# A change to a kernel

A Trainium2 kernel in Tile. Each change is traced through the code before it is run; then its result is given, and at the end why.

## The inputs

From the reference program:

~~~python
D_MODEL = 1024
BATCH = 1
SEQ = 512
DEPTH = 1
D_CONV = D_MODEL // 2
CONV_WIDTH = 31
GROUP_DIM = 64
N_HEADS = 8
N_KV_HEADS = 2
HEAD_DIM = 64
D_ATTN = N_HEADS * HEAD_DIM
D_KV = N_KV_HEADS * HEAD_DIM
WINDOW = 128
BLOCK = 128
D_IN = 2 * D_CONV + D_ATTN + 2 * D_KV
N_GROUPS = 4
EXPERTS_PER_GROUP = 8
N_EXPERTS = N_GROUPS * EXPERTS_PER_GROUP
TOP_K = 2
D_EXPERT = D_MODEL // 4
ALPHA = (2.0 * DEPTH) ** 0.25
BETA = (8.0 * DEPTH) ** -0.25
EPS = 1e-5
NEG_INF = -1e30
kernel_name = "hymba_conformer_swa_sink_hmoe_deepnorm_adaln"
_drawn_inputs = setup_inputs
def setup_inputs(seed: int = 0) -> dict:
    key = jax.random.key(seed)
    ks = jax.random.split(key, 32)
    L, D = DEPTH, D_MODEL
    nrm = lambda k, shp, s: jax.random.normal(k, shp, jnp.float32) * s
    col_scale = jnp.concatenate([
        jnp.full((2 * D_CONV,), BETA), jnp.ones((D_ATTN + D_KV,)), jnp.full((D_KV,), BETA)])
    return {
        "x": nrm(ks[0], (BATCH, SEQ, D), 1.0),
        "c": nrm(ks[1], (BATCH, D), 1.0),
        "w_ada": nrm(ks[2], (L, D, 6 * D), 0.5 * D ** -0.5),
        "b_ada": nrm(ks[3], (L, 6 * D), 0.02),
        "w_in": nrm(ks[4], (L, D, D_IN), D ** -0.5) * col_scale,
        "b_in": nrm(ks[5], (L, D_IN), 0.02),
        "conv_w": nrm(ks[6], (L, CONV_WIDTH, D_CONV), CONV_WIDTH ** -0.5),
        "conv_b": nrm(ks[7], (L, D_CONV), 0.02),
        "conv_ln_g": 1.0 + nrm(ks[8], (L, D_CONV), 0.02),
        "conv_ln_b": nrm(ks[9], (L, D_CONV), 0.02),
        "conv_out_g": 1.0 + nrm(ks[10], (L, D_CONV), 0.02),
        "sinks": nrm(ks[11], (L, N_HEADS), 0.5),
        "attn_out_g": 1.0 + nrm(ks[12], (L, D_ATTN), 0.02),
        "w_out": nrm(ks[13], (L, D_CONV + D_ATTN, D), (D_CONV + D_ATTN) ** -0.5 * BETA),
        "b_out": nrm(ks[14], (L, D), 0.02),
        "ln1_g": 1.0 + nrm(ks[15], (L, D), 0.02),
        "ln1_b": nrm(ks[16], (L, D), 0.02),
        "w_router_group": nrm(ks[17], (L, D, N_GROUPS), D ** -0.5),
        "b_router_group": nrm(ks[18], (L, N_GROUPS), 0.01),
        "w_router_expert": nrm(ks[19], (L, D, N_EXPERTS), D ** -0.5),
        "b_router_expert": nrm(ks[20], (L, N_EXPERTS), 0.01),
        "w_gate": nrm(ks[21], (L, N_EXPERTS, D, D_EXPERT), D ** -0.5 * BETA),
        "w_up": nrm(ks[22], (L, N_EXPERTS, D, D_EXPERT), D ** -0.5 * BETA),
        "w_down": nrm(ks[23], (L, N_EXPERTS, D_EXPERT, D), D_EXPERT ** -0.5 * BETA),
        "ln2_g": 1.0 + nrm(ks[24], (L, D), 0.02),
        "ln2_b": nrm(ks[25], (L, D), 0.02),
    }
def setup_inputs(seed=0):
    import zlib
    import numpy as np
    out = dict(_drawn_inputs(seed))
    spreads = {}
    factors = {'b_ada': 4.806,
     'b_in': 5.545,
     'conv_b': 7.882,
     'conv_ln_g': 8.0,
     'conv_ln_b': 8.0,
     'conv_out_g': 8.0,
     'sinks': 8.0,
     'attn_out_g': 8.0,
     'b_out': 8.0,
     'ln1_g': 2.848,
     'ln1_b': 2.85,
     'w_router_group': 4.556,
     'b_router_group': 8.0,
     'w_router_expert': 4.519,
     'b_router_expert': 8.0,
     'w_gate': 4.15,
     'w_up': 3.991,
     'w_down': 4.012,
     'ln2_g': 2.859,
     'ln2_b': 2.806}
    for name, (base, spread) in spreads.items():
        noise = np.random.default_rng([zlib.crc32(name.encode()), seed]).standard_normal(out[name].shape)
        drawn = base * np.exp(spread * noise) if base else spread * noise
        out[name] = __import__('jax').numpy.asarray(drawn.astype(out[name].dtype))
    for name, factor in factors.items():
        out[name] = (out[name] * factor).astype(out[name].dtype)
    return out
~~~

## The kernel

This version passes the check below. Parts that the changes do not touch are left out, as marked.

~~~python
from contextlib import ExitStack
import concourse.bass as bass
import concourse.tile as tile
from concourse import mybir
from concourse.masks import make_identity
from concourse._compat import with_exitstack
F32 = mybir.dt.float32
F32R = mybir.dt.float32r
BF = mybir.dt.bfloat16
I32 = mybir.dt.int32
U32 = mybir.dt.uint32
AF = mybir.ActivationFunctionType
ALU = mybir.AluOpType
ET = mybir.EngineType
AX = mybir.AxisListType
P = 128
SEQ = 512
D = 1024
NB = 4
KD = 8
NE = 32
FE = 256
DC = 512
TAPS = 31
ALPHA = 2.0 ** 0.25
EPS = 1e-5
BIGN = -1e30
NOSLOT = 4096.0
@with_exitstack
def hymba_block(ctx, tc, x, c, w_ada, b_ada, w_in, b_in, conv_w, conv_b, conv_ln_g, conv_ln_b,
# ... lines 31 to 37 left out
    def pool(name, bufs=1, **kw):
        return ctx.enter_context(tc.tile_pool(name=name, bufs=bufs, **kw))
# ... lines 40 to 44 left out
    ps = ps1.enter_context(tc.tile_pool(name="ps", bufs=1, space=bass.MemoryType.PSUM))
    mid = ExitStack()
    pm_ = mid.enter_context(tc.tile_pool(name="mid", bufs=1))
    p1 = ExitStack()
    ph = p1.enter_context(tc.tile_pool(name="ph", bufs=1, side="right"))
    pc1 = p1.enter_context(tc.tile_pool(name="cst1", bufs=1, side="right"))
    inp = ExitStack()
    pi = inp.enter_context(tc.tile_pool(name="inp", bufs=1, side="right"))
    def psA(name):
        return ps.tile([P, 512], F32, tag="A", name=name, bufs=4)
    def psB(name):
        return ps.tile([P, 512], F32, tag="B", name=name, bufs=2)
    def pstp(name):
        return ps.tile([P, 512], F32, tag="tp", name=name, bufs=2)
    def w4(name, dt=F32):
        return pr.tile([P, D], dt, tag="w4", name=name, bufs=4)
    def k2(name, dt=F32):
        return ph.tile([P, 512], dt, tag="k2", name=name, bufs=3)
    def bcast(ap, n):
        return bass.AP(tensor=ap.tensor, offset=ap.offset, ap=[[0, n]] + [list(a) for a in ap.ap])
    V, S, T, G = nc.vector, nc.scalar, nc.tensor, nc.gpsimd
    class Ring:
        def __init__(self, pl, n):
            self.pl, self.n, self.todo, self.out, self.end = pl, n, [], 0, 0
        def push(self, key, load):
            self.todo.append((key, load))
            self.pump()
        def pump(self):
            while self.todo and self.out < self.end + self.n:
                key, load = self.todo.pop(0)
                ck[key] = self.pl.tile([P, 2048], F32, tag="ck", name="ck_" + "_".join(map(str, key)))
                load(ck[key])
                self.out += 1
        def done(self, n=1):
            self.end += n
            self.pump()
    ck = {}
    RW, RS = Ring(ringW, NRW), Ring(ringS, NRS)
# ... lines 83 to 85 left out
    xacc = cst.tile([P, NB, D], F32, name="xacc")
# ... lines 87 to 93 left out
    small_loads = []
    def later_load(dst, src):
        small_loads.append((dst, src))
    def some(n):
        for _ in range(min(n, len(small_loads))):
            nc.sync.dma_start(*small_loads.pop(0))
    def stage_rows(key, src, n):
        r = nrow[0]
        rows[key] = r
        nrow[0] += n
        later_load(stg[r:r + n, :], src)
# ... lines 105 to 110 left out
    for key, src in (("bq", b_in[0, 1024:1536]), ("ag", attn_out_g[0])):
# ... lines 112 to 117 left out
    bm = pi.tile([P, 2, 512], F32, name="bm")
# ... lines 119 to 121 left out
    sinkb = pc1.tile([P, 8], F32, name="sinkb")
    later_load(sinkb, bcast(sinks[0], P))
    brb = pc1.tile([P, 40], F32, name="brb")
# ... lines 125 to 127 left out
    wr = pc1.tile([P, KD, 40], F32, name="wr")
# ... lines 129 to 131 left out
    l1g = cst.tile([P, KD], F32, name="l1g")
    later_load(l1g, ln1_g[0].rearrange("(p k) -> p k", k=KD))
    l1b = cst.tile([P, KD], F32, name="l1b")
    later_load(l1b, ln1_b[0].rearrange("(p k) -> p k", k=KD))
    def load_ada0(a, i):
        def go(t):
            src = w_ada[2 * i * P:2 * (i + 1) * P, 0:2048].rearrange("(kk p) (v h n) -> p kk v h n", kk=2, v=2, h=2)
            tv = t.rearrange("p (kk v n) -> p kk v n", kk=2, v=2)
            for kk in range(2):
                nc.sync.dma_start(tv[:, kk], src[:, kk, :, a, :])
        return go
    def load_in(c0, c1=None):
        def go(t):
            tv = t.rearrange("p (k c) -> p k c", k=KD)
            if c1 is None:
                nc.sync.dma_start(tv, w_in[:, c0:c0 + 256].rearrange("(k p) c -> p k c", p=P))
            else:
                for s, c_ in enumerate((c0, c1)):
                    nc.sync.dma_start(tv[:, :, s * P:(s + 1) * P], w_in[:, c_:c_ + P].rearrange("(k p) c -> p k c", p=P))
        return go
    def load_ada(s, k):
        return lambda t: nc.sync.dma_start(t, w_ada[k * P:(k + 1) * P, s * 2048:(s + 1) * 2048])
# ... lines 154 to 171 left out
    ident = cst.tile([P, P], F32, name="ident")
    make_identity(nc, ident)
    identb = pc1.tile([P, P], BF, name="identb")
    G.tensor_copy(identb, ident)
    sel = pc1.tile([P, 2], F32, name="sel")
    V.tensor_add(sel, ident[:, 0:64:32], ident[:, 64:128:32])
    bd = pc1.tile([P, P], F32, name="bd")
# ... lines 179 to 181 left out
    on512 = pc1.tile([P, P], F32, name="on512")
    V.memset(on512, 1.0 / DC)
    onesb = cst.tile([P, P], BF, name="onesb")
    V.memset(onesb, 1.0)
    triu = cst.tile([P, P], BF, name="triu")
    G.affine_select(out=triu, in_=onesb, pattern=[[1, P]], compare_op=ALU.is_gt, fill=0.0,
                    base=0, channel_multiplier=-1)
    maskf = k2("maskf")[:, 0:256]
    V.memset(maskf, 0.0)
    G.affine_select(out=maskf[:, 0:128], in_=maskf[:, 0:128], pattern=[[1, P]],
                    compare_op=ALU.is_gt, fill=BIGN, base=0, channel_multiplier=-1)
    G.affine_select(out=maskf[:, 128:256], in_=maskf[:, 128:256], pattern=[[-1, P]],
                    compare_op=ALU.is_ge, fill=BIGN, base=0, channel_multiplier=1)
    maskb = pc1.tile([P, 256], BF, name="maskb")
    G.tensor_copy(maskb, maskf)
    iota1 = cst.tile([P, 512], F32, name="iota1")
    G.iota(iota1, pattern=[[1, 512]], base=1, channel_multiplier=0, allow_small_or_imprecise_dtypes=True)
    iota0 = cst.tile([P, 32], F32, name="iota0")
    G.iota(iota0, pattern=[[1, 32]], base=0, channel_multiplier=0, allow_small_or_imprecise_dtypes=True)
    epst = cst.tile([P, 1], F32, name="epst")
    V.memset(epst, EPS)
    mhalf = cst.tile([P, 1], F32, name="mhalf")
    V.memset(mhalf, -0.5)
    s4 = cst.tile([P, NB, 2, 4], F32, name="s4")
# ... lines 206 to 210 left out
    colc = pc1.tile([P, 24], F32, name="colc")
    V.tensor_copy(colc, tp[:, 0:24])
    sil = pc1.tile([P, KD], F32, name="sil")
    S.activation(sil, colc[:, 0:KD], AF.Silu)
    crep = pc1.tile([P, KD, 32], F32, name="crep")
    V.tensor_copy(crep, sil[:, :, None].to_broadcast([P, KD, 32]))
    bsc1 = pc1.tile([P, KD], F32, name="bsc1")
    V.tensor_scalar(bsc1, colc[:, 16:24], 1.0, None, op0=ALU.add)
    col = pc1.tile([P, 64], F32, name="col")
    cw = pc1.tile([P, NB, 32], F32, name="cw")
    def C(key, i=0, n=1):
        r = rows[key] + i
        return col[:, r:r + n]
    def columns():
        tp = pstp("tp_stg")
        T.transpose(tp[:, 0:64], stg, ident[0:64, 0:64])
        V.tensor_copy(col, tp[:, 0:64])
        tp = pstp("tp_cw")
        for g in range(4):
            T.transpose(tp[:, g * 32:g * 32 + TAPS], cws[:, g * P:(g + 1) * P], ident[:TAPS, :TAPS])
        V.tensor_copy(cw[:, :, 0:TAPS], tp[:, :P].rearrange("p (g t) -> p g t", t=32)[:, :, 0:TAPS])
    xT = ph.tile([P, KD, SEQ], F32, tag="b16", name="xT", bufs=1)
    def x_t(k):
        tp = pstp("tp_x")
        for b in range(NB):
            T.transpose(tp[:, b * P:(b + 1) * P], xacc[:, b, k * P:(k + 1) * P], ident)
        (V.tensor_copy if k % 2 else S.copy)(xT[:, k, :], tp)
    def ada0(acc, a, i):
        t = ck["a0", a, i].rearrange("p (kk v n) -> p kk v n", kk=2, v=2)
        for kk in range(2):
            for v in range(2):
                j = 2 * kk + v
                T.matmul(acc[j * 32:(j + 1) * 32, :], crep[:, 2 * i + kk, :], t[:, kk, v, :], start=i == 0,
                         stop=i == 3, tile_position=(0, j * 32))
        RS.done()
    sh1 = pc1.tile([P, KD], F32, name="sh1")
    sc1 = pc1.tile([P, KD], F32, name="sc1")
    def finish0(acc, a):
        ms = k2("ms0")
        V.tensor_copy(ms, acc)
        pc = pstp("pc0")[:, 0:8]
        for q in range(4):
            T.matmul(pc[:, 2 * q:2 * q + 2], ms[:, q * P:(q + 1) * P], sel, start=True, stop=True)
        pv = pc.rearrange("p (q v) -> p v q", v=2)
        ks = slice(4 * a, 4 * a + 4)
        V.tensor_add(sc1[:, ks], pv[:, 1, :], bsc1[:, ks])
        V.tensor_add(sh1[:, ks], pv[:, 0, :], colc[:, 8 + 4 * a:12 + 4 * a])
    hh = pi.tile([P, KD, SEQ], F32R, name="hh")
    hl = pi.tile([P, KD, SEQ], F32R, name="hl")
    def h_hi(k):
        S.activation(hh[:, k, :], xT[:, k, :], AF.Identity, bias=sh1[:, k:k + 1], scale=sc1[:, k:k + 1])
    def h_lo(k):
        V.tensor_scalar(xT[:, k, :], xT[:, k, :], sc1[:, k:k + 1], sh1[:, k:k + 1], op0=ALU.mult, op1=ALU.add)
        V.tensor_sub(hl[:, k, :], xT[:, k, :], hh[:, k, :].bitcast(F32))
    vp = pm_.tile([P, 4, 30 + SEQ], F32, name="vp")
    V.memset(vp[:, :, 0:30], 0.0)
    kT = pm_.tile([P, SEQ], F32, name="kT")
    vt = pm_.tile([P, NB, P], F32, name="vt")
    units = []
    def src_u(g, half):
        return lambda: [ck["u", g].rearrange("p (k c) -> p k c", k=KD)[:, :, half * P:(half + 1) * P]]
    def src_q(j):
        return lambda: [ck["q", s].rearrange("p (k c) -> p k c", k=KD)[:, :, j * 64:(j + 1) * 64] for s in range(2)]
    def src_kv(half):
        return lambda: [ck["kv",].rearrange("p (k c) -> p k c", k=KD)[:, :, half * P:(half + 1) * P]]
    def split(u, a):
        srcs = units[u][1]()
        hi, lo = [pi.tile([P, 512], F32R, tag="w2", name=n, bufs=8).rearrange("p (k c) -> p k c", k=4)
                  for n in ("whi", "wlo")]
        w = P // len(srcs)
        for i, src in enumerate(srcs):
            cs = slice(i * w, (i + 1) * w)
            S.activation(hi[:, :, cs], src[:, 4 * a:4 * a + 4, :], AF.Copy)
            V.tensor_sub(lo[:, :, cs], src[:, 4 * a:4 * a + 4, :], hi[:, :, cs].bitcast(F32))
        return hi, lo
    def mm(acc, w, a):
        hi, lo = w
        for i, (l, r) in enumerate(((hi, hh), (lo, hh), (hi, hl))):
            for k in range(4):
                T.matmul(acc, l[:, k, :], r[:, 4 * a + k, :], start=a == 0 and i == 0 and k == 0,
                         stop=a == 1 and i == 2 and k == 3)
    vtaps, ptaps = [], []
    def conv_groups(gs):
        yps = {}
        def v(g, j):
            if j == 0:
                V.tensor_scalar(y[:, g, :], vp[:, g, 0:SEQ], cw[:, g, 0:1], C("cb", g), op0=ALU.mult, op1=ALU.add)
            else:
                V.scalar_tensor_tensor(y[:, g, :], vp[:, g, j:j + SEQ], cw[:, g, j:j + 1], y[:, g, :],
                                       op0=ALU.mult, op1=ALU.add)
        def p(g, j):
            if j == 1:
                yps[g] = pm_.tile([P, SEQ], F32, tag="yp", name="yp", bufs=2)
                S.activation(yps[g], vp[:, g, j:j + SEQ], AF.Copy, scale=cw[:, g, j:j + 1])
                return
            t = pm_.tile([P, SEQ], F32, tag="yt", name="yt", bufs=2)
            S.activation(t, vp[:, g, j:j + SEQ], AF.Copy, scale=cw[:, g, j:j + 1])
            G.tensor_tensor(yps[g], yps[g], t, op=ALU.add)
        def m(g):
            G.tensor_tensor(y[:, g, :], y[:, g, :], yps[g], op=ALU.add)
# ... lines 311 to 314 left out
    def fill(nv, np_):
        for lst, n in ((vtaps, nv), (ptaps, np_)):
            for _ in range(min(n, len(lst))):
                lst.pop(0)()
    held = {}
    def post_ua(g, acc):
        held[g] = acc
    def post_ub(g, acc):
        sg = pm_.tile([P, 512], F32, tag="sg", name="sg", bufs=2)
        S.activation(sg, acc, AF.Sigmoid, bias=C("bu", 4 + g))
        V.scalar_tensor_tensor(vp[:, g, 30:], held[g], C("bu", g), sg, op0=ALU.add, op1=ALU.mult)
        if g % 2:
            conv_groups((g - 1, g))
        RW.done()
    def post_q(j, acc):
        S.activation(qT[:, j, :], acc, AF.Identity, bias=C("bq", j))
        if j == 3:
            RW.done(2)
    def post_k(acc):
        S.activation(kT, acc, AF.Identity, bias=C("bkv", 0))
    def post_v(acc):
        vT = pm_.tile([P, 512], F32, tag="sg", name="vT", bufs=2)
        S.activation(vT, acc, AF.Identity, bias=C("bkv", 1))
        tp = pstp("tp_v")
        for b in range(NB):
            T.transpose(tp[:, b * P:(b + 1) * P], vT[:, b * P:(b + 1) * P], ident)
        V.tensor_copy(vt.rearrange("p b c -> p (b c)"), tp)
        RW.done()
# ... lines 343 to 349 left out
    modd = dram.tile([2, 4, 512], F32, name="modd")
    flat = modd.rearrange("s j n -> s (j n)")
# ... lines 352 to 367 left out
    def step(n):
        for _ in range(n):
            next(lat, None)
# ... lines 371 to 400 left out
    y = ph.tile([P, KD, SEQ], F32, tag="b16", name="y", bufs=1)
# ... lines 402 to 419 left out
    sh2 = cst.tile([P, KD], F32, name="sh2")
    sc2 = cst.tile([P, KD], F32, name="sc2")
# ... lines 422 to 425 left out
    pa_ = att.enter_context(tc.tile_pool(name="att", bufs=1, side="right", reuse_waits="tile"))
    def load_wo(o):
        def go(t):
            tv = t.rearrange("p (k c) -> p k c", k=2)
            if o < 2:
                nc.sync.dma_start(tv, w_out[o * 256:(o + 1) * 256, :].rearrange("(k p) c -> p k c", p=P))
            else:
                wv = w_out[512:1024, :].rearrange("(s j c) n -> s c j n", s=2, j=4)
                for s in range(2):
                    nc.sync.dma_start(tv[s * 64:(s + 1) * 64], wv[s][:, 2 * (o - 2):2 * (o - 1), :])
        return go
# ... lines 437 to 440 left out
    def exp_table():
        i = S.preload_act_table_set("natural_log_exp_and_others")
        tc.keep_in_program_order(i)
        tc.issue_after(i)
    def rstd(pm, nm):
        rt = pa_.tile([P, 512], F32, tag="t2", name=nm, bufs=4)
        S.activation(rt, pm, AF.Ln, bias=epst)
        S.activation(rt, rt, AF.Exp, scale=-0.5)
        return rt
    sinkj = pc1.tile([P, 8], F32, name="sinkj")
# ... lines 451 to 468 left out
    def soft(b):
        k0 = 0 if b else 1
        sp = st_[b]
        ex = pa_.tile([P, 4, 2, 256], F32, tag="ex", name="ex", bufs=2)
        nm = pa_.tile([P, 8], F32, tag="nm", name="nm", bufs=2)
        es = pa_.tile([P, 8], F32, tag="es", name="es", bufs=2)
        rs = pa_.tile([P, 8], F32, tag="rs", name="rs", bufs=2)
# ... lines 476 to 497 left out
    def values(b):
# ... lines 499 to 501 left out
        for kt in range(k0, 2):
            for s in range(2):
# ... lines 504 to 506 left out
                pT = pa_.tile([P, 512], F32, tag="pT", name="pT", bufs=4)
# ... lines 508 to 514 left out
        sq = pa_.tile([P, 512], F32, tag="t2", name="sqa", bufs=4)
        S.activation(sq, po, AF.Square)
        st_[b] = po, sq
    def att_rms(b):
        po, sq = st_[b]
        pm = pstp("pm")
        T.matmul(pm, bd, sq, start=True, stop=True)
        rt = rstd(pm, "rta")
        for j in range(4):
            js = slice(j * P, (j + 1) * P)
            V.scalar_tensor_tensor(yA[:, j, b * P:(b + 1) * P], po[:, js], C("ag", j), rt[:, js],
                                   op0=ALU.mult, op1=ALU.mult)
    def conv_mean():
        pm = pstp("lnm")
        for g in range(4):
            T.matmul(pm, on512, y[:, g, :], start=g == 0, stop=g == 3)
        for g in range(4):
            V.tensor_sub(y[:, g, :], y[:, g, :], pm)
            S.activation(vp[:, g, 0:512], y[:, g, :], AF.Square)
    def conv_norm():
        pv = pstp("lnv")
        for g in range(4):
            T.matmul(pv, on512, vp[:, g, 0:512], start=g == 0, stop=g == 3)
        rc = rstd(pv, "rc")
        for g in range(4):
            V.tensor_mul(y[:, g, :], y[:, g, :], rc)
    def conv_silu():
        for g in range(4):
            i = S.activation(y[:, g, :], y[:, g, :], AF.Silu, bias=C("cbb", g), scale=C("cg", g))
            tc.keep_in_program_order(i)
            if g == 0:
                tc.issue_after(i)
        exp_table()
        for g in range(4):
            S.activation(vp[:, g, 0:512], y[:, g, :], AF.Square)
    def conv_rms():
        pms = []
        for g in range(4):
            pms.append(psA("rm"))
            T.matmul(pms[g], bd, vp[:, g, 0:512], start=True, stop=True)
        for g in range(4):
            rt = rstd(pms[g], "rtr")
            V.scalar_tensor_tensor(y[:, g, :], y[:, g, :], C("cog", g), rt, op0=ALU.mult, op1=ALU.mult)
# ... lines 558 to 580 left out
    if "yc" in dbg:
        nc.sync.dma_start(dbg["yc"], y)
    mid.close()
    att.close()
    ringB = pool("ringB", NRB, reuse_waits="tile")
    rws = ExitStack()
    pr = rws.enter_context(tc.tile_pool(name="rows", bufs=1, side="right", reuse_waits="tile"))
    row = {}
    for nm_, src in (("g1", flat[0, 0:1024]), ("bo", b_out[0]), ("lg", ln1_g[0]), ("lb", ln1_b[0])):
        row[nm_] = pr.tile([P, D], F32, name="r" + nm_)
        nc.sync.dma_start(row[nm_], bcast(src, P))
    G.tensor_tensor(row["bo"], row["bo"], row["g1"], op=ALU.mult)
    for b in range(NB):
        V.scalar_tensor_tensor(xacc[:, b, :], xacc[:, b, :], ALPHA, row["bo"], op0=ALU.mult, op1=ALU.add)
    G.tensor_scalar(row["lg"], row["lg"], ALPHA, None, op0=ALU.mult)
    G.tensor_scalar(row["lb"], row["lb"], ALPHA, None, op0=ALU.mult)
    seq = [ringW] * NRW + [ringS] * (NRS - 4) + [ringB] * NRB + [ringS] * 4
    NR = len(seq)
    nck = [0]
    W = {}
    def echunk(name, dt=F32):
        t = seq[nck[0] % NR].tile([P, 2048], dt, tag="ck", name=name)
        nck[0] += 1
        return t
    def load_gu(e, a):
        t = echunk(f"gu{e}_{a}").rearrange("p (m k f) -> p m k f", m=2, k=4)
        for m, w in enumerate((w_gate, w_up)):
            nc.sync.dma_start(t[:, m], w[e].rearrange("(p k) f -> p k f", k=KD)[:, 4 * a:4 * a + 4, :])
        W[e, a] = t
    def load_dn(e):
        t = echunk(f"dn{e}").rearrange("p (k n) -> p k n", k=2)
        nc.sync.dma_start(t, w_down[e].rearrange("(k p) n -> p k n", p=P))
        W[e, 2] = t
    loads = []
    for q in range(8):
        es = [8 * j + q for j in range(4)]
        for e in es:
            loads += [lambda e=e, a=a: load_gu(e, a) for a in range(2)] + [lambda e=e: load_dn(e)]
    def emit_loads(upto):
        while loads and nck[0] < upto:
            loads.pop(0)()
    emit_loads(NR - 4)
    xhd = dram.tile([SEQ, D], F32, name="xhd")
# ... lines 624 to 629 left out
    Gc = cst.tile([P, KD], F32, name="Gc")
    Bc = cst.tile([P, KD], F32, name="Bc")
    Aall = cst.tile([P, NB, 32], BF, name="Aall")
    def router_weights():
        tc.keep_in_program_order(V.tensor_scalar(sc2, sc2, 1.0, None, op0=ALU.add))
        V.tensor_mul(Gc, l1g, sc2)
        V.tensor_mul(Bc, l1b, sc2)
        V.tensor_add(Bc, Bc, sh2)
        Bb = w4("Bb").rearrange("p (k t) -> p k t", k=KD)
        V.tensor_copy(Bb, Bc[:, :, None].to_broadcast([P, KD, P]))
        pl = pstp("tp_rb")
        for k in range(KD):
            T.matmul(pl[:, 0:40], Bb[:, k, :], wr[:, k, :], start=k == 0, stop=k == KD - 1)
        V.tensor_add(brb, brb, pl[:, 0:40])
        V.tensor_mul(wr, wr, Gc[:, :, None].to_broadcast([P, KD, 40]))
    def small(nm, n, dt=F32):
        return pr.tile([P, n], dt, tag=f"s_{nm}{n}", name=nm, bufs=2 if nm in ("mv", "ve", "rst", "nmr", "st") else 1)
    sx = {}
    def oproj(b, hf):
        t = xacc[:, b, :]
        if hf == 0:
            sx[b, "st"] = small("st", 12)
        st = sx[b, "st"]
        fs = slice(hf * 512, (hf + 1) * 512)
# ... lines 654 to 657 left out
        V.tensor_mul(tm, po, row["g1"][:, fs])
        V.tensor_add(t[:, fs], t[:, fs], tm)
        V.bn_stats(st[:, hf * 6:(hf + 1) * 6], t[:, fs])
    def norm1(b):
        t = xacc[:, b, :]
        mv = small("mv", 2)
        V.bn_aggr(mv, sx[b, "st"])
        ve = small("ve", 1)
        V.tensor_scalar(ve, mv[:, 1:2], EPS, None, op0=ALU.add)
        rst = small("rst", 1)
        G.tensor_tensor(rst, ve, mhalf, op=ALU.pow)
        nmr = small("nmr", 1)
        V.scalar_tensor_tensor(nmr, mv[:, 0:1], -1.0, rst, op0=ALU.mult, op1=ALU.mult)
        xh = w4("xh")
        xhv = xh.rearrange("t (k p) -> t p k", p=P)
        tv = t.rearrange("t (p k) -> t p k", k=KD)
        h = P if b < NB - 1 else P // 2
        S.activation(xhv[:, 0:h], tv[:, 0:h], AF.Identity, bias=nmr, scale=rst)
        if h < P:
            V.tensor_scalar(xhv[:, h:], tv[:, h:], rst, nmr, op0=ALU.mult, op1=ALU.add)
        nc.sync.dma_start(xhd[b * P:(b + 1) * P, :], xh)
        G.tensor_tensor(tv, xhv, row["lg"].rearrange("t (p k) -> t p k", k=KD), op=ALU.mult)
        G.tensor_tensor(t, t, row["lb"], op=ALU.add)
        sx[b, "xh"] = xh
    def logits(b, pl):
        xh = sx[b, "xh"]
        xhT = w4("xhT").rearrange("p (k t) -> p k t", k=KD)
        for hf in range(2):
            tp = pstp("tp_h")
            for q in range(4):
                T.transpose(tp[:, q * P:(q + 1) * P], xh[:, (4 * hf + q) * P:(4 * hf + q + 1) * P], ident)
            (V.tensor_copy if hf else S.copy)(xhT[:, 4 * hf:4 * hf + 4, :].rearrange("p k t -> p (k t)"), tp)
        for k in range(KD):
            T.matmul(pl, xhT[:, k, :], wr[:, k, :], start=k == 0, stop=k == KD - 1)
    def route(bs, pl, back):
        n = len(bs)
        b0 = bs[0]
        lg = small("lg", 40 * n).rearrange("p (b c) -> p b c", b=n)
        V.tensor_add(lg, pl, brb[:, None, :].to_broadcast([P, n, 40]))
        g8 = small("g8", 8 * n).rearrange("p (b c) -> p b c", b=n)
        gi = small("gi", 8 * n, U32).rearrange("p (b c) -> p b c", b=n)
# ... lines 699 to 720 left out
        E = small("E", 64 * n).rearrange("p (c e) -> p c e", e=32)
# ... lines 722 to 736 left out
        es = small("es", n)
# ... lines 738 to 749 left out
        V.tensor_scalar(rk, rk, 1.0, None, op0=ALU.add)
        for i, b in enumerate(bs):
            L = pr.tile([P, 2, 4, 32], F32R, tag="L", name="L", bufs=2)
# ... lines 753 to 756 left out
            for k in range(2):
                R = k2("R", F32R)
# ... lines 759 to 768 left out
    def nothing():
        pass
# ... lines 771 to 782 left out
    NS = 8 + 4 * 32
    tk = cst.tile([P, NS], F32, name="tk")
    gt = cst.tile([P, NS], F32, name="gt")
    tk2 = cst.tile([P, 32], F32, name="tk2")
    gt2 = cst.tile([P, 32], F32, name="gt2")
    ixa = cst.tile([P, NS], F32, name="ixa")
    idx = cst.tile([P, NS], I32, name="idx")
    def index(c0, c1):
        V.tensor_scalar(ixa[:, c0:c1], tk[:, c0:c1], 0.0, NOSLOT, op0=ALU.is_equal, op1=ALU.mult)
        V.scalar_tensor_tensor(idx[:, c0:c1], tk[:, c0:c1], -1.0, ixa[:, c0:c1], op0=ALU.add, op1=ALU.add)
# ... lines 793 to 795 left out
    p1.close()
    mo = pool("mo", side="right", reuse_waits="tile")
    xgb, xgx = [], []
    for lst, n in ((xgb, 1), (xgx, NX + 1)):
        for i in range(n):
            t = mo.tile([P, D], F32, name=f"xg{n}_{i}")
            G.memset(t, 0.0)
            lst.append(t)
    def gather(slot, t, r=P):
        G.indirect_dma_start(out=t[0:r], out_offset=None, in_=xhd,
                             in_offset=bass.IndirectOffsetOnAxis(ap=idx[0:r, slot:slot + 1], axis=0),
                             bounds_check=SEQ - 1, oob_is_err=False)
# ... lines 808 to 810 left out
    cnt = cst.tile([P, 32], I32, name="cnt")
    V.tensor_copy(cnt, pcn)
    tmp = mo.tile([P, 4, 512], F32, name="gs")
# ... lines 814 to 830 left out
    V.tensor_copy(tmp[:, 3, :], psx)
    xsl = tmp[:, 3, :].rearrange("p (j a e) -> p j a e", j=4, a=4)
    V.tensor_copy(tk[:, 8:NS].rearrange("p (j e) -> p j e", j=4), xsl[:, :, 0, :])
    index(8, NS)
    V.tensor_add(gt[:, 8:NS].rearrange("p (j e) -> p j e", j=4), xsl[:, :, 1, :], xsl[:, :, 2, :])
    if "xhd" in dbg:
        nc.sync.dma_start(dbg["xhd"], xhd)
        nc.sync.dma_start(dbg["x1d"].rearrange("(b p) n -> p b n", p=P), xacc)
        nc.sync.dma_start(dbg["tk"], tk)
        nc.sync.dma_start(dbg["gt"], gt)
        nc.sync.dma_start(dbg["cnt"], cnt)
    ps1.close()
    pe = pool("pe", space=bass.MemoryType.PSUM, reuse_waits="tile")
    def psR(name):
        return pe.tile([P, 512], F32, tag="r", name=name, bufs=7)
    ctx.enter_context(tc.manual_schedule())
    g2r = mo.tile([P, D], F32, name="g2r")
    nc.sync.dma_start(g2r, bcast(flat[1, 1024:2048], P))
    sel2 = mo.tile([P, 64], F32, name="sel2")
    V.tensor_add(sel2, ident[:, 0:64], ident[:, 64:128])
    def to_xt(xg, nm="x", n=P):
        xt = mo.tile([P, KD, P], F32, name="xt" + nm)[:, :, 0:n]
        for hf in range(2):
            tp = psR("tp_g")
            for q in range(4):
                T.transpose(tp[:, q * n:(q + 1) * n], xg[0:n, (4 * hf + q) * P:(4 * hf + q + 1) * P], ident[0:n, 0:n])
            for q in range(4):
                k = 4 * hf + q
                if q < XTA:
                    S.activation(xt[:, k, :], tp[:, q * n:(q + 1) * n], AF.Identity, bias=Bc[:, k:k + 1],
                                 scale=Gc[:, k:k + 1])
                else:
                    V.tensor_scalar(xt[:, k, :], tp[:, q * n:(q + 1) * n], Gc[:, k:k + 1], Bc[:, k:k + 1],
                                    op0=ALU.mult, op1=ALU.add)
        return xt
    def one_hot(tcol):
        oh = mo.tile([P, SEQ], F32R, tag="oh", name="oh", bufs=NOH)
        V.tensor_scalar(oh, iota1, tcol, None, op0=ALU.is_equal)
        return oh
    def fold(e, eng=G):
        eng.tensor_tensor(W[e, 2], W[e, 2], g2r[:, None, :].to_broadcast([P, 2, D]), op=ALU.mult)
    def scaled(pys, gate):
        ys = []
        for n in range(2):
            yh = mo.tile([P, 512], F32R, tag="yh", name="yh", bufs=2)
            yl = mo.tile([P, 512], F32R, tag="yl", name="yl", bufs=2)
            S.activation(yh, pys[n], AF.Copy, scale=gate)
            V.scalar_tensor_tensor(yl, pys[n], gate, yh.bitcast(F32), op0=ALU.mult, op1=ALU.subtract)
            ys.append((yh, yl))
        return ys
    def add(pc, b, n):
        fs = slice(n * 512, (n + 1) * 512)
        V.tensor_add(xacc[:, b, fs], xacc[:, b, fs], pc)
    def combine(oh, ys):
        for n in range(2):
            pcs = [psR("pc") for b in range(NB)]
            for i in range(2):
                for b, pc in enumerate(pcs):
                    T.matmul(pc, oh[:, b * P:(b + 1) * P], ys[n][i], start=i == 0, stop=i == 1)
            for b, pc in enumerate(pcs):
                add(pc, b, n)
    def extra(slot, e, xt):
        at = mo.tile([P, 2, P], F32, tag="at", name="at", bufs=1)
        oh = one_hot(tk[:, slot:slot + 1])
        def a_t(a, k):
            tp = psR("tp_a")
            T.transpose(tp[:, 0:P], a, ident)
            V.tensor_copy(at[:, k, :], tp[:, 0:P])
        gus = [psR("gu0"), psR("gu1")]
        for h in range(2):
            for k in range(KD):
                T.matmul(gus[h][:, 0:FE], xt[:, k, :], W[e, k // 4][:, :, k % 4, h * P:(h + 1) * P],
                         start=k == 0, stop=k == KD - 1)
                if h and k == 4:
                    a_t(a, 0)
            a = mo.tile([P, P], F32, tag="a", name="a", bufs=2)
            S.activation(a, gus[h][:, 0:P], AF.Silu)
            V.tensor_mul(a, a, gus[h][:, P:FE])
        pys = [psR("py0"), psR("py1")]
        for k in range(2):
            if k:
                a_t(a, 1)
            for n in range(2):
                T.matmul(pys[n], at[:, k, :], W[e, 2][:, k, n * 512:(n + 1) * 512], start=k == 0, stop=k == 1)
        combine(oh, scaled(pys, gt[:, slot:slot + 1]))
    def extra64(e, xt):
        at = mo.tile([P, 2, P], F32, tag="at", name="at", bufs=1)
        oh = one_hot(tk2[:, e:e + 1])
        def part(h):
            gp = psR("gp2")
            for k in range(4):
                for i in range(2):
                    T.matmul(gp[i * 64:(i + 1) * 64, 0:FE], xt[:, 2 * k + i, :],
                             W[e, k // 2][:, :, (2 * k + i) % 4, h * P:(h + 1) * P],
                             start=k == 0, stop=k == 3, tile_position=(0, i * 64))
            gs = mo.tile([P, FE], F32, tag="gs2", name="gs2", bufs=2)
            S.copy(gs, gp[:, 0:FE])
            return gs
        def act(h, gs):
            ag = psR("ag")
            for i in range(2):
                T.matmul(ag[:, i * 64:(i + 1) * 64], gs[:, i * P:(i + 1) * P], sel2, start=True, stop=True)
            a = mo.tile([P, P], F32, tag="a", name="a", bufs=2)[:, 0:64]
            S.activation(a, ag[:, 0:64], AF.Silu)
            V.tensor_mul(at[:, h, 0:64], a, ag[:, 64:128])
        gs0 = part(0)
        gs1 = part(1)
        act(0, gs0)
        act(1, gs1)
        pys = [psR("py0"), psR("py1")]
        for n in range(2):
            for k in range(2):
                T.matmul(pys[n][k * 64:(k + 1) * 64, :], at[:, k, 0:64], W[e, 2][:, k, n * 512:(n + 1) * 512],
                         start=True, stop=True, tile_position=(0, k * 64))
        combine(oh, scaled(pys, gt2[:, e:e + 1]))
    ENG = [ET.PE, ET.Activation, ET.DVE, ET.Pool]
    ns = {}
    def count(e, engines):
        return nc.values_load(cnt[0:1, e:e + 1], min_val=0, max_val=SEQ, engines=engines,
                              skip_runtime_bounds_check_because="counts of 512 tokens")
    def counts(q):
        if q < 8:
            ns[q] = [count(8 * j + q, ENG) for j in range(4)]
    def fetch(q, j):
        e = 8 * j + q
        n = count(e, [ET.Pool])
        with tc.If(n > 32):
            with tc.If(n > 96) as big:
                gather(8 + e, xgx[j])
            with big.Else():
                gather(8 + e, xgx[j], 64)
    def more(q, j, n):
        e = 8 * j + q
        bufs = [xgx[j], xgx[NX]]
        def block(b):
            if b < 3:
                with tc.If(n > 32 + P * (b + 1)):
                    gather(8 + 32 * (b + 1) + e, bufs[(b + 1) % 2])
            extra(8 + 32 * b + e, e, to_xt(bufs[b % 2]))
            if b < 3:
                with tc.If(n > 32 + P * (b + 1)):
                    block(b + 1)
        with tc.If(n > 32):
            with tc.If(n > 96) as big:
                block(0)
            with big.Else():
                extra64(e, to_xt(bufs[0], n=64))
    def base(q, es, xt, mid, nxt):
        oh = one_hot(tk[:, q:q + 1])
        gu = pe.tile([P, 512], F32, name="gub")
        for k in range(KD):
            for j, e in enumerate(es):
                T.matmul(gu[j * 32:(j + 1) * 32, :], xt[:, k, j * 32:(j + 1) * 32], W[e, k // 4][:, :, k % 4, :],
                         start=k == 0, stop=k == KD - 1, tile_position=(0, j * 32))
            if k == 3:
                mid()
        a = mo.tile([P, FE], F32, name="ab")
        S.activation(a, gu[:, 0:FE], AF.Silu)
        V.tensor_mul(a, a, gu[:, FE:2 * FE])
        xt = nxt()
        at = mo.tile([P, 2, P], F32, name="atb")
        tp = psR("tp_a")
        for k in range(2):
            T.transpose(tp[:, k * P:(k + 1) * P], a[:, k * P:(k + 1) * P], ident)
        V.tensor_copy(at.rearrange("p k t -> p (k t)"), tp[:, 0:2 * P])
        pys = []
        for n in range(2):
            py = psR("py")
            for k in range(2):
                for j, e in enumerate(es):
                    T.matmul(py[j * 32:(j + 1) * 32, :], at[:, k, j * 32:(j + 1) * 32],
                             W[e, 2][:, k, n * 512:(n + 1) * 512], start=k == 0, stop=k == 1,
                             tile_position=(0, j * 32))
            pys.append(py)
        return xt, oh, scaled(pys, gt[:, q:q + 1])
    counts(0)
    for j in range(4):
        fetch(0, j)
    xt = to_xt(xgb[0], "b")
    for q in range(8):
        es = [8 * j + q for j in range(4)]
        if q < 7:
            gather(q + 1, xgb[0])
        for j in range(4):
            fold(es[j])
            more(q, j, ns[q][j])
            if q < 7:
                fetch(q + 1, j)
        xt, oh, ys = base(q, es, xt, lambda: counts(q + 1), (lambda: to_xt(xgb[0], "b")) if q < 7 else (lambda: None))
        if q < 7:
            combine(oh, ys)
        emit_loads(12 * (q + 1) + NR)
    rows2 = echunk("rw").rearrange("p (a n) -> p a n", a=2)
    for i, src in enumerate((ln2_g[0], ln2_b[0])):
        nc.sync.dma_start(rows2[:, i, :], bcast(src, P))
    for b in range(NB):
        t = xacc[:, b, :]
        for n in range(2):
            pc = psR("pc")
            for i in range(2):
                T.matmul(pc, oh[:, b * P:(b + 1) * P], ys[n][i], start=i == 0, stop=i == 1)
            add(pc, b, n)
        st = mo.tile([P, 12], F32, tag="stf", name="stf", bufs=2)
        for hf in range(2):
            V.bn_stats(st[:, hf * 6:(hf + 1) * 6], t[:, hf * 512:(hf + 1) * 512])
        mv = mo.tile([P, 2], F32, tag="mvf", name="mvf", bufs=2)
        V.bn_aggr(mv, st)
        ve = mo.tile([P, 1], F32, tag="vef", name="vef", bufs=2)
        V.tensor_scalar(ve, mv[:, 1:2], EPS, None, op0=ALU.add)
        rst = mo.tile([P, 1], F32, tag="rstf", name="rstf", bufs=2)
        G.tensor_tensor(rst, ve, mhalf, op=ALU.pow)
        nmr = mo.tile([P, 1], F32, tag="nmrf", name="nmrf", bufs=2)
        V.scalar_tensor_tensor(nmr, mv[:, 0:1], -1.0, rst, op0=ALU.mult, op1=ALU.mult)
        S.activation(t, t, AF.Identity, bias=nmr, scale=rst)
        V.tensor_mul(t, t, rows2[:, 0, :])
        V.tensor_add(t, t, rows2[:, 1, :])
        nc.sync.dma_start(out[b * P:(b + 1) * P, :], t)
TCK = dict(schedule_with_timeline_sim=True)
NPT = 12
NVF = 5
NPF = 3
NRW = 3
NRS = 5
NRB = 7
NX = 4
NOH = 2
XTA = 4
_INS = ['x', 'c', 'w_ada', 'b_ada', 'w_in', 'b_in', 'conv_w', 'conv_b', 'conv_ln_g', 'conv_ln_b',
        'conv_out_g', 'sinks', 'attn_out_g', 'w_out', 'b_out', 'ln1_g', 'ln1_b', 'w_router_group',
        'b_router_group', 'w_router_expert', 'b_router_expert', 'w_gate', 'w_up', 'w_down', 'ln2_g', 'ln2_b']
_OUTS = [((1, 512, 1024), 'float32')]
def kernel(**inputs):
# ... lines 1063 to 1067 left out
    for name in _INS:
        a = _np.ascontiguousarray(inputs[name])
        arrays[f"in_{name}_dram"] = a
        args.append(nc.dram_tensor(f"in_{name}_dram", a.shape, mybir.dt.from_np(a.dtype), kind="ExternalInput").ap())
    for i, (shape, dtype) in enumerate(_OUTS):
        dt = mybir.dt.from_np(_np.dtype(dtype))
        args.append(nc.dram_tensor(f"out_{i}_dram", shape, dt, kind="ExternalOutput").ap())
# ... lines 1075 to 1079 left out
~~~

## The check

Each version is built for the chip and then run in the instruction-level simulator with its race detector on. The run must end, and the outputs must be finite and agree with the reference within bounds. A version can fail by a data race, a semaphore race, a deadlock, NaN or inf, wrong values, a read of memory that it has not written, or a refusal by the build. The simulator fills memory that was never written with NaN and refuses most reads of bytes that still belong to an earlier tile. Tile gives a tile its slot at its first write; tiles of one tag take their slots in the order in which the code first writes them, while other ready work may be reordered; a deadlock over slots is found when the kernel is built.

## Change 1, to the kernel above

~~~diff
--- before.py
+++ after.py
@@ -586,14 +586,13 @@
     rws = ExitStack()
     pr = rws.enter_context(tc.tile_pool(name="rows", bufs=1, side="right", reuse_waits="tile"))
     row = {}
-    for nm_, src in (("g1", flat[0, 0:1024]), ("bo", b_out[0]), ("lg", ln1_g[0]), ("lb", ln1_b[0])):
+    for nm_, src in (("g1", flat[0, 0:1024]), ("bo", b_out[0]), ("lg", ln1_g[0])):
         row[nm_] = pr.tile([P, D], F32, name="r" + nm_)
         nc.sync.dma_start(row[nm_], bcast(src, P))
     G.tensor_tensor(row["bo"], row["bo"], row["g1"], op=ALU.mult)
     for b in range(NB):
         V.scalar_tensor_tensor(xacc[:, b, :], xacc[:, b, :], ALPHA, row["bo"], op0=ALU.mult, op1=ALU.add)
     G.tensor_scalar(row["lg"], row["lg"], ALPHA, None, op0=ALU.mult)
-    G.tensor_scalar(row["lb"], row["lb"], ALPHA, None, op0=ALU.mult)
     seq = [ringW] * NRW + [ringS] * (NRS - 4) + [ringB] * NRB + [ringS] * 4
     NR = len(seq)
     nck = [0]
@@ -677,7 +676,6 @@
             V.tensor_scalar(xhv[:, h:], tv[:, h:], rst, nmr, op0=ALU.mult, op1=ALU.add)
         nc.sync.dma_start(xhd[b * P:(b + 1) * P, :], xh)
         G.tensor_tensor(tv, xhv, row["lg"].rearrange("t (p k) -> t p k", k=KD), op=ALU.mult)
-        G.tensor_tensor(t, t, row["lb"], op=ALU.add)
         sx[b, "xh"] = xh
     def logits(b, pl):
         xh = sx[b, "xh"]
@@ -846,6 +844,8 @@
     ctx.enter_context(tc.manual_schedule())
     g2r = mo.tile([P, D], F32, name="g2r")
     nc.sync.dma_start(g2r, bcast(flat[1, 1024:2048], P))
+    l1br = tmp[:, 2:4, :].rearrange("p a n -> p (a n)")
+    nc.sync.dma_start(l1br, bcast(ln1_b[0], P))
     sel2 = mo.tile([P, 64], F32, name="sel2")
     V.tensor_add(sel2, ident[:, 0:64], ident[:, 64:128])
     def to_xt(xg, nm="x", n=P):
@@ -869,13 +869,19 @@
         return oh
     def fold(e, eng=G):
         eng.tensor_tensor(W[e, 2], W[e, 2], g2r[:, None, :].to_broadcast([P, 2, D]), op=ALU.mult)
-    def scaled(pys, gate):
+    def scaled(pys, gate, g2=False):
         ys = []
         for n in range(2):
             yh = mo.tile([P, 512], F32R, tag="yh", name="yh", bufs=2)
             yl = mo.tile([P, 512], F32R, tag="yl", name="yl", bufs=2)
-            S.activation(yh, pys[n], AF.Copy, scale=gate)
-            V.scalar_tensor_tensor(yl, pys[n], gate, yh.bitcast(F32), op0=ALU.mult, op1=ALU.subtract)
+            if g2:
+                t = tmp[:, n, :]
+                V.scalar_tensor_tensor(t, pys[n], gate, g2r[:, n * 512:(n + 1) * 512], op0=ALU.mult, op1=ALU.mult)
+                S.copy(yh, t)
+                V.tensor_sub(yl, t, yh.bitcast(F32))
+            else:
+                S.activation(yh, pys[n], AF.Copy, scale=gate)
+                V.scalar_tensor_tensor(yl, pys[n], gate, yh.bitcast(F32), op0=ALU.mult, op1=ALU.subtract)
             ys.append((yh, yl))
         return ys
     def add(pc, b, n):
@@ -912,7 +918,7 @@
                 a_t(a, 1)
             for n in range(2):
                 T.matmul(pys[n], at[:, k, :], W[e, 2][:, k, n * 512:(n + 1) * 512], start=k == 0, stop=k == 1)
-        combine(oh, scaled(pys, gt[:, slot:slot + 1]))
+        combine(oh, scaled(pys, gt[:, slot:slot + 1], e % 8 == 7))
     def extra64(e, xt):
         at = mo.tile([P, 2, P], F32, tag="at", name="at", bufs=1)
         oh = one_hot(tk2[:, e:e + 1])
@@ -942,7 +948,7 @@
             for k in range(2):
                 T.matmul(pys[n][k * 64:(k + 1) * 64, :], at[:, k, 0:64], W[e, 2][:, k, n * 512:(n + 1) * 512],
                          start=True, stop=True, tile_position=(0, k * 64))
-        combine(oh, scaled(pys, gt2[:, e:e + 1]))
+        combine(oh, scaled(pys, gt2[:, e:e + 1], e % 8 == 7))
     ENG = [ET.PE, ET.Activation, ET.DVE, ET.Pool]
     ns = {}
     def count(e, engines):
@@ -975,76 +981,110 @@
                 block(0)
             with big.Else():
                 extra64(e, to_xt(bufs[0], n=64))
-    def base(q, es, xt, mid, nxt):
+    def base(q, xt):
+        es = [8 * j + q for j in range(4)]
+        last = q == 7
         oh = one_hot(tk[:, q:q + 1])
         gu = pe.tile([P, 512], F32, name="gub")
-        for k in range(KD):
-            for j, e in enumerate(es):
-                T.matmul(gu[j * 32:(j + 1) * 32, :], xt[:, k, j * 32:(j + 1) * 32], W[e, k // 4][:, :, k % 4, :],
-                         start=k == 0, stop=k == KD - 1, tile_position=(0, j * 32))
-            if k == 3:
-                mid()
+        def gate_up(ks, js):
+            for k in ks:
+                for j in js:
+                    T.matmul(gu[j * 32:(j + 1) * 32, :], xt[:, k, j * 32:(j + 1) * 32], W[es[j], k // 4][:, :, k % 4, :],
+                             start=k == 0, stop=k == KD - 1, tile_position=(0, j * 32))
+        def down(py, n, js):
+            for k in range(2):
+                for j in js:
+                    T.matmul(py[j * 32:(j + 1) * 32, :], at[:, k, j * 32:(j + 1) * 32],
+                             W[es[j], 2][:, k, n * 512:(n + 1) * 512], start=k == 0, stop=k == 1,
+                             tile_position=(0, j * 32))
+        if last:
+            gate_up(range(KD), range(3))
+            more(q, 3, ns[q][3])
+            for b in range(NB):
+                V.scalar_tensor_tensor(xacc[:, b, :], l1br, ALPHA, xacc[:, b, :], op0=ALU.mult, op1=ALU.add)
+            gate_up(range(KD), [3])
+        else:
+            gate_up(range(4), range(4))
+            counts(q + 1)
+            gate_up(range(4, KD), range(4))
         a = mo.tile([P, FE], F32, name="ab")
         S.activation(a, gu[:, 0:FE], AF.Silu)
         V.tensor_mul(a, a, gu[:, FE:2 * FE])
-        xt = nxt()
+        if last:
+            nxt = [[residual(b, n) for n in range(2)] for b in range(2)]
+        else:
+            nxt = to_xt(xgb[0], "b")
         at = mo.tile([P, 2, P], F32, name="atb")
         tp = psR("tp_a")
         for k in range(2):
             T.transpose(tp[:, k * P:(k + 1) * P], a[:, k * P:(k + 1) * P], ident)
         V.tensor_copy(at.rearrange("p k t -> p (k t)"), tp[:, 0:2 * P])
-        pys = []
-        for n in range(2):
-            py = psR("py")
-            for k in range(2):
-                for j, e in enumerate(es):
-                    T.matmul(py[j * 32:(j + 1) * 32, :], at[:, k, j * 32:(j + 1) * 32],
-                             W[e, 2][:, k, n * 512:(n + 1) * 512], start=k == 0, stop=k == 1,
-                             tile_position=(0, j * 32))
-            pys.append(py)
-        return xt, oh, scaled(pys, gt[:, q:q + 1])
+        pys = [psR("py") for n in range(2)]
+        for js in [[0, 1, 2], [3]] if last else [[0, 1, 2, 3]]:
+            for n in range(2):
+                down(pys[n], n, js)
+        return nxt, oh, scaled(pys, gt[:, q:q + 1], last)
+    def residual(b, n):
+        pc = psR("pc")
+        T.matmul(pc, ident, xacc[:, b, n * 512:(n + 1) * 512], start=True, stop=False)
+        return pc
     counts(0)
     for j in range(4):
         fetch(0, j)
     xt = to_xt(xgb[0], "b")
     for q in range(8):
-        es = [8 * j + q for j in range(4)]
         if q < 7:
             gather(q + 1, xgb[0])
         for j in range(4):
-            fold(es[j])
-            more(q, j, ns[q][j])
+            if q < 7:
+                fold(8 * j + q)
+            if q < 7 or j < 3:
+                more(q, j, ns[q][j])
             if q < 7:
                 fetch(q + 1, j)
-        xt, oh, ys = base(q, es, xt, lambda: counts(q + 1), (lambda: to_xt(xgb[0], "b")) if q < 7 else (lambda: None))
+        xt, oh, ys = base(q, xt)
         if q < 7:
             combine(oh, ys)
         emit_loads(12 * (q + 1) + NR)
     rows2 = echunk("rw").rearrange("p (a n) -> p a n", a=2)
     for i, src in enumerate((ln2_g[0], ln2_b[0])):
         nc.sync.dma_start(rows2[:, i, :], bcast(src, P))
+    def f_small(nm, n):
+        return mo.tile([P, n], F32, tag=nm, name=nm, bufs=2)
+    def f_add(b):
+        G.tensor_tensor(xacc[:, b, :], xacc[:, b, :], rows2[:, 1, :], op=ALU.add)
+        nc.sync.dma_start(out[b * P:(b + 1) * P, :], xacc[:, b, :])
+    pcs = xt
     for b in range(NB):
+        if b >= len(pcs):
+            pcs.append([residual(b, n) for n in range(2)])
+        st = f_small("stf", 12)
+        for n in range(2):
+            pc = pcs[b][n]
+            for i in range(2):
+                T.matmul(pc, oh[:, b * P:(b + 1) * P], ys[n][i], start=False, stop=i == 1, skip_group_check=True)
+            V.bn_stats(st[:, n * 6:(n + 1) * 6], pc)
+        mv = f_small("mvf", 2)
+        V.bn_aggr(mv, st)
+        ve = f_small("vef", 1)
+        V.tensor_scalar(ve, mv[:, 1:2], EPS, None, op0=ALU.add)
+        rst = f_small("rstf", 1)
+        G.tensor_tensor(rst, ve, mhalf, op=ALU.pow)
+        if b:
+            f_add(b - 1)
         t = xacc[:, b, :]
         for n in range(2):
-            pc = psR("pc")
-            for i in range(2):
-                T.matmul(pc, oh[:, b * P:(b + 1) * P], ys[n][i], start=i == 0, stop=i == 1)
-            add(pc, b, n)
-        st = mo.tile([P, 12], F32, tag="stf", name="stf", bufs=2)
-        for hf in range(2):
-            V.bn_stats(st[:, hf * 6:(hf + 1) * 6], t[:, hf * 512:(hf + 1) * 512])
-        mv = mo.tile([P, 2], F32, tag="mvf", name="mvf", bufs=2)
-        V.bn_aggr(mv, st)
-        ve = mo.tile([P, 1], F32, tag="vef", name="vef", bufs=2)
-        V.tensor_scalar(ve, mv[:, 1:2], EPS, None, op0=ALU.add)
-        rst = mo.tile([P, 1], F32, tag="rstf", name="rstf", bufs=2)
-        G.tensor_tensor(rst, ve, mhalf, op=ALU.pow)
-        nmr = mo.tile([P, 1], F32, tag="nmrf", name="nmrf", bufs=2)
-        V.scalar_tensor_tensor(nmr, mv[:, 0:1], -1.0, rst, op0=ALU.mult, op1=ALU.mult)
-        S.activation(t, t, AF.Identity, bias=nmr, scale=rst)
-        V.tensor_mul(t, t, rows2[:, 0, :])
-        V.tensor_add(t, t, rows2[:, 1, :])
-        nc.sync.dma_start(out[b * P:(b + 1) * P, :], t)
+            fs = slice(n * 512, (n + 1) * 512)
+            V.scalar_tensor_tensor(t[:, fs], pcs[b][n], mv[:, 0:1], rows2[:, 0, fs], op0=ALU.subtract, op1=ALU.mult)
+        if b < NB - 1:
+            S.activation(t, t, AF.Copy, scale=rst)
+        else:
+            V.scalar_tensor_tensor(t[:, 0:512], t[:, 0:512], rst, rows2[:, 1, 0:512], op0=ALU.mult, op1=ALU.add)
+            S.activation(t[:, 512:D], t[:, 512:D], AF.Copy, scale=rst)
+            G.tensor_tensor(t[:, 512:D], t[:, 512:D], rows2[:, 1, 512:D], op=ALU.add)
+            for n in range(2):
+                fs = slice(n * 512, (n + 1) * 512)
+                nc.sync.dma_start(out[b * P:(b + 1) * P, fs], t[:, fs])
 TCK = dict(schedule_with_timeline_sim=True)
 NPT = 12
 NVF = 5
~~~

### Trace

1. Hunks in order.
- H1, H2: the `row["lb"]` load and its ALPHA scaling go; pool `rows` loses one tile.
- H3: `norm1` no longer adds `row["lb"]` to `xacc`.
- H4: new view `l1br = tmp[:, 2:4, :]`, filled by a broadcast DMA of `ln1_b`.
- H5: `scaled` gains a `g2` path using `tmp[:, n, :]`, `g2r`, tags `yh`, `yl`.
- H6, H7: `extra`, `extra64` pass `e % 8 == 7`.
- H8: `base` is rewritten. For q = 7 it calls `more(7, 3)` between `gate_up` calls, adds `ALPHA*l1br`, and takes four `residual` tiles from tag `r` (bufs=7).
- H9: `fold` is skipped for q = 7, and `more(7, 3)` leaves the outer loop.
- H10: the final LayerNorm reads PSUM `pcs`; new `f_add`; new stores to `out`.

2. Is the ln1 bias added once, in the right layout? `G.tensor_tensor(tv, xhv, row["lg"]...)` leaves `xacc` in natural column order. `l1br` is `ln1_b[0]` in natural order, [128, 1024]. The add `(l1br*ALPHA)+xacc` runs for b = 0..3, outside any `If`, before `residual`. Between `norm1` and that point the printed code only adds to `xacc` through `add`, so the sum is unchanged. `Bc` uses `l1b`, which is untouched.

3. Who writes `tmp`? The DMA into `tmp[:, 2:4]` follows the readers of `xsl` (`tk`, `gt`) in program order, in the same tile, so Tile orders it after them. The `g2` path writes `tmp[:, 0]` or `tmp[:, 1]` before it reads them, and these are disjoint from slices 2:4. Lines 814 to 830, which use `tmp` earlier, are left out.

4. Is `g2r` applied once for q = 7? The experts are 7, 15, 23, 31; all have `e % 8 == 7` and none is folded. `base` passes `last`. `t = (pys*gate)*g2r[:, n*512:...]` scales output columns, as `fold` did on `W[e, 2]`. The operands are one PSUM tensor, one SBUF tensor and a pointer scalar, all starting at partition 0. `S.copy(yh, t)` writes F32R as the old `AF.Copy` did, and `yl = t - yh`. The values agree.

5. Is the split accumulation in `gu` safe? `gate_up(range(KD), range(3))` writes partitions 0:96, each quadrant with `start=k == 0`. `gate_up(range(KD), [3])` later writes 96:128. The Trainium skill, "PSUM — Partial Sum Buffer", states that a start matmul clears written-bits only over its bank and the quadrants it writes, so quadrants 0 to 2 keep their sums. `more` uses `psR` banks and tile `xtx`, not `gub` or `xtb`. The same rule covers `down` with `[0,1,2]` then `[3]`.

6. Slot count on tag `r` for q < 7: `to_xt` takes two `tp_g`, each released after its copies. Then come `tp_a` and two `py`, then four `pc` for each `n` in `combine`. `yh`/`yl` with bufs=2 free both `py`. The tiles that must be live at once stay under 7, and `bufs=7` with `gub` is 8 banks.

7. Slot count for q = 7. First writes in code order:
- `residual(0,0)`, `(0,1)`, `(1,0)`, `(1,1)`: slots 1 to 4.
- `tp_a`: slot 5.
- `down(pys[0], 0, ...)`: slot 6. `down(pys[1], 1, ...)`: slot 7.

That is exactly 7. Do older tiles still hold a slot? The tiles of `more(7, 3)` are allocated and finished inside the `If`, whose last `add` precedes the residuals. All seven are available. `tp_a` is released by `V.tensor_copy(at...)` and the `py` tiles by `scaled`.

8. Tail loop, slots. `pcs = xt` is the list `nxt` of length 2.
- b = 0, 1: no new tile. `pcs[0]` is released after `V.scalar_tensor_tensor(t[:, fs], pcs[b][n], ...)`.
- b = 2: `2 >= 2`, two new tiles into freed slots.
- b = 3: `3 >= 3`, two more.

Every releasing instruction precedes the new writer in program order, so no cycle forms. The `f_small` tags (bufs=2) are read within their own trip. `one_hot` for q = 7 is held across `more(7, 3)`, whose `extra` takes the second of NOH = 2 slots. In nested `block(b+1)` the earlier `oh` is released by its `combine` first. `yh`, `yl` in `more` are released before the `scaled` of `base`.

9. Do the open groups accumulate correctly? `T.matmul(pc, ident, xacc[...], start=True, stop=False)` writes all 128 partitions by 512 columns of its own bank and sets every bit. No other start matmul reaches that bank while the tile is live. The two `start=False` matmuls add `oh.T @ yh` and `oh.T @ yl`. `ident` and `xacc` are both F32, [128,128] and [128,512]. `skip_group_check=True` waives the group check for these two. The Trainium skill does not say whether an F32 and an F32R matmul may share a group; it gives fp32 accumulation in PSUM for non-transpose matmuls.

10. Does `residual(0..1)` see the final `xacc`? It is issued after `more(7, 0..3)`, all earlier `combine` calls and the `l1br` add. The base contribution of q = 7 arrives through the matmuls of step 9. Trip b overwrites `xacc[:, b]` only after `residual(b, n)` has read it; `residual(2)` reads block 2, which trips 0 and 1 do not write.

11. LayerNorm arithmetic: `(pc - mean)*g`, then `*rst`, then `+ ln2_b`, which matches the old form. `bn_stats` takes one PSUM input of 512 values. GpSimd touches SBUF only.

12. Stores.
- b = 0: `if b` is false; block 0 is scaled by `rst`.
- b = 1: `f_add(0)` adds the bias and stores rows 0:128.
- b = 2: `f_add(1)` stores rows 128:256.
- b = 3: `f_add(2)` stores rows 256:384, and the `else` branch stores rows 384:512 in two halves, each with scale and bias applied.

All 512 rows are written. The diff's line counts give 110 new lines for the hunk, with no trailing `f_add` needed, since block 3 takes its bias inside the branch.

13. Ring chunks. `emit_loads(12*(q+1)+NR)` and `echunk("rw")` keep their places. `W` chunks of group 7 are last read in `base(7)`, before the tail. `rows2` waits only on a chunk of an earlier expert. SBUF use does not grow.

14. Neighbours. `S.activation(t, t, AF.Copy, scale=rst)` uses a pointer scale, the form `scaled` has. All new waits are generated by Tile from tile accesses. The removed blocks held no manual waits or semaphores.

15. Weighing. No fault is certain. The riskiest access is the `start=False` accumulation onto `residual` tiles held across `tp_a` and both `py`. It is closed by `bufs=7` meeting a peak of exactly 7 and by the `start=True` matmul covering each whole bank. Remaining possible faults, in order: a build refusal of the mixed-dtype group or of the `gu` group split around an `If`, then a slot deadlock with no spare slot. The forecast is a pass.

Verdict before the run: it passes the check (chance of passing: 66 in 100).

### Result

The version deadlocked.

~~~text
DeadlockException: Deadlock detected!
Tile oh_19789 (needed by I-19763, BassTileConditionalBlock from kernel.py::979) is waiting for a slot of tag 'oh' (without tag= or offset=, a tile's tag is its name) of pool 'mo' (bufs=2); only 1 of that tag's slots is held (by oh_19736), but this control-flow block can't start until as many are free as its body uses.
If the tiles on a line above must be live at the same time, raise bufs= for their tag or give some of them another tag.
  line 1115, in kernel: with tile.TileContext(nc, **TCK) as tc:
~~~

## Trying a fix

The tile that waits, `oh_19789`, is needed by the conditional block from line 979; the hunk header puts `block(0)` at line 981, so 979 is `with tc.If(n > 32):` in `more`. Its body creates `oh` tiles in up to four nested `extra` calls and in `extra64`, rotating through both slots of `NOH = 2`. The block starts only when both are free. `oh_19736` holds one: the rewritten `base` calls `one_hot` first, and for q = 7 then calls `more(q, 3, ns[q][3])`, while that tile is read only by the tail matmuls. Step 8 counted one further slot, not the block's whole demand. The repair must leave both slots free at `more`. Creating base's `oh` afterwards does so without more SBUF; no earlier statement of `base` reads it.

~~~diff
--- before.py
+++ after.py
@@ -985,5 +985,4 @@
         es = [8 * j + q for j in range(4)]
         last = q == 7
-        oh = one_hot(tk[:, q:q + 1])
         gu = pe.tile([P, 512], F32, name="gub")
         def gate_up(ks, js):
@@ -1008,4 +1007,5 @@
             counts(q + 1)
             gate_up(range(4, KD), range(4))
+        oh = one_hot(tk[:, q:q + 1])
         a = mo.tile([P, FE], F32, name="ab")
         S.activation(a, gu[:, 0:FE], AF.Silu)
~~~

At the entry of `more(7, 3)` no `oh` tile is live, since `combine` released that of q = 6. Nor is any tag `r`, `yh` or `yl` slot held; `gub` and `xtb` have tags that `more` does not use. The move adds no tile and changes no value. What the build had not reached remains open: the exact count of seven `r` tiles after the block, the split groups and the F32 with F32R accumulation. None looks faulty, so a pass is likely. Chance of passing: 84 in 100.

The patched version stopped with an error in the simulator.

~~~text
RuntimeError: Attempt to read from psum tensor pc_20299 but that data is in the middle of an accumulation group. 
~~~

### A second try, on top of the first

The first cause was right: the deadlock over `oh` is gone, and the simulator now shows a fault that it hid. The message names `pc_20299`, a `pc` tile read in the middle of an accumulation group. In `combine` each `pc` group opens and closes with plain matmuls, as in the passing kernel. Only `residual` opens one with `stop=False`, leaving its end to the tail loop. There `stop=i == 1` does set stop on the second matmul, but both matmuls carry `skip_group_check=True`; likely such a matmul leaves the group's state untouched. The group stays open when `V.bn_stats` reads `pc`. The three matmuls cover the same output and form one ordinary group, so the flag should go. Ending the group in `residual` instead would leave two accumulations outside any checked group.

~~~diff
--- before.py
+++ after.py
@@ -1063,5 +1063,5 @@
             pc = pcs[b][n]
             for i in range(2):
-                T.matmul(pc, oh[:, b * P:(b + 1) * P], ys[n][i], start=False, stop=i == 1, skip_group_check=True)
+                T.matmul(pc, oh[:, b * P:(b + 1) * P], ys[n][i], start=False, stop=i == 1)
             V.bn_stats(st[:, n * 6:(n + 1) * 6], pc)
         mv = f_small("mvf", 2)
~~~

The matmul on `ident` opens the group over the whole bank, the `yh` matmul continues it and the `yl` matmul closes it before `V.bn_stats`. Each of the eight tail tiles has its own bank, so no other start clears its bits. The group check now applies; it might object to F32 followed by F32R in one group, the main risk. The later LayerNorm arithmetic and stores read soundly but have not yet been shown by a run. Chance of passing: 83 in 100.

The patched version passed the check.

The run confirms both edits together; it does not show alone that removing the flag closes the group, and the patched version was not run on a chip. The first edit cures the deadlock. The second moves no matmul and no read: by the printed lines it only satisfies the simulator's group check. The patches keep the change, giving up only an early `one_hot`, also for q < 7, where nothing required it. "Each of the eight tail tiles has its own bank" is false: tag `r` has `bufs=7`, so later tiles reuse freed banks.

## Why change 1 failed

The deadlock rule comes from the first message: a control-flow block "can't start until as many are free as its body uses". In the original kernel every `more(q, j, ...)` ran before `base`, after `combine(oh, ys)` had released the previous group's `oh`. The held tile's last readers follow the block, so neither could go first. That objection is the builder's: no program results.

The second rule is the simulator's: it refuses a read of a PSUM tile whose accumulation group is still open. The runs agree with a stop under `skip_group_check=True` not ending a group that a plain matmul opened. The order of the matmuls and of the read stayed the same. The Trainium skill, "PSUM — Partial Sum Buffer", gives the stop flag no observable effect on hardware and allows a synchronised read in the middle of a group.

On a chip. The build stops while the instructions are being ordered, so no program exists and nothing reaches a chip.

The trace in hindsight. Step 8 reached the place and closed it wrongly. It counted tiles live at one moment and assumed, unchecked, that an `If` takes slots one tile at a time as straight code does. The printed code showed the new condition: `more` now stood between `one_hot` and the last reader of `oh`, its body writes that tag at five calls, and in the original no `oh` was held at any `more`.

Step 9 noted that `skip_group_check=True` waives a check for two matmuls, but did not ask whether their stop would still close the group that the unflagged matmul in `residual` opened.

Step 15 ranked the wrong risks, and its "slot deadlock with no spare slot" concerned tag `r`. Step 15's "peak of exactly 7" on `r` is too high. Seven tiles are first written there, 4 + 1 + 2, but `down` needs `at`, which is copied out of `tp_a`, so `tp_a` is read out before the first `py` is written and at most six are live at once. Those seven tiles, the F32 and F32R group and the `gu` split around the `If` all stand in the patched version. Step 12's appeal to "110 new lines" supports nothing, though its store count holds.

To carry over. When a change moves a `tc.If` block between a tile's first write and its last read, list the tags written inside the block and check whether the held tile shares one. A block whose body writes that tag several times may need every slot free at entry, whatever the live count inside. When matmuls of one accumulation group carry different check flags, ask whether the stop is still counted before the read.
